# A change to a kernel

A Trainium2 kernel in raw Bass. Each change is traced through the code before it is run; then its result is given, and at the end why.

## The inputs

From the reference program:

~~~python
D_MODEL = 2048
BATCH = 1
SEQ = 256
DEPTH = 1
DEC_BATCH = 8
DEC_SEQ = 16
PAST_LEN = 128
CHUNK = 64
HEAD_DIM = 128
A_HEADS = 8
A_LEFT_CHUNKS = 8
A_WINDOW = A_LEFT_CHUNKS * CHUNK
REL_CLIP = 128
B_HEADS = 8
FOX_QBLOCK = 128
A_WIDTH = A_HEADS * HEAD_DIM
B_WIDTH = B_HEADS * HEAD_DIM
PEER_HEADS = 8
PEER_NKEYS = 128
PEER_EXPERTS = PEER_NKEYS * PEER_NKEYS
PEER_TOPK = 16
PEER_QDIM = 256
PEER_HALF = PEER_QDIM // 2
PEER_TOK_BLOCK = 64
FORGET_BIAS_INIT = 3.0
EPS = 1e-6
IN_SPLITS = (A_WIDTH, A_WIDTH, A_WIDTH, B_WIDTH, B_WIDTH, B_WIDTH, B_HEADS, D_MODEL, D_MODEL)
IN_WIDTH = sum(IN_SPLITS)
ATT_SCALE = HEAD_DIM ** -0.5
kernel_name = "hybrid_stream_chunkband_fox_peer_step"
_drawn_inputs = setup_inputs
def setup_inputs(seed: int = 0) -> dict:
    key = jax.random.key(seed)
    ks = jax.random.split(key, 24)
    nrm = lambda k, shape, scale: jax.random.normal(k, shape, jnp.float32) * scale
    la = min(A_WINDOW, PAST_LEN)
    return {
        "x_prompt": nrm(ks[0], (BATCH, SEQ, D_MODEL), 1.0),
        "x_sample": nrm(ks[1], (DEC_BATCH, DEC_SEQ, D_MODEL), 1.0),
        "cache_a_k": nrm(ks[2], (DEPTH, DEC_BATCH, la, A_HEADS, HEAD_DIM), 1.0),
        "cache_a_v": nrm(ks[3], (DEPTH, DEC_BATCH, la, A_HEADS, HEAD_DIM), 1.0),
        "cache_b_k": nrm(ks[4], (DEPTH, DEC_BATCH, PAST_LEN, B_HEADS, HEAD_DIM), 1.0),
        "cache_b_v": nrm(ks[5], (DEPTH, DEC_BATCH, PAST_LEN, B_HEADS, HEAD_DIM), 1.0),
        "cache_b_lf": jax.nn.log_sigmoid(FORGET_BIAS_INIT + nrm(ks[6], (DEPTH, DEC_BATCH, PAST_LEN, B_HEADS), 1.0)),
        "ln1": 1.0 + nrm(ks[7], (DEPTH, D_MODEL), 0.02),
        "w_in": nrm(ks[8], (DEPTH, D_MODEL, IN_WIDTH), D_MODEL ** -0.5),
        "b_f": FORGET_BIAS_INIT + nrm(ks[9], (DEPTH, B_HEADS), 0.5),
        "qn_a": 1.0 + nrm(ks[10], (DEPTH, HEAD_DIM), 0.02),
        "kn_a": 1.0 + nrm(ks[11], (DEPTH, HEAD_DIM), 0.02),
        "qn_b": 1.0 + nrm(ks[12], (DEPTH, HEAD_DIM), 0.02),
        "kn_b": 1.0 + nrm(ks[13], (DEPTH, HEAD_DIM), 0.02),
        "rel_bias": nrm(ks[14], (DEPTH, A_HEADS, 2 * REL_CLIP + 1), 0.1),
        "w_br_a": nrm(ks[15], (DEPTH, A_WIDTH, D_MODEL), A_WIDTH ** -0.5),
        "w_br_b": nrm(ks[16], (DEPTH, B_WIDTH, D_MODEL), B_WIDTH ** -0.5),
        "w_out": nrm(ks[17], (DEPTH, D_MODEL, D_MODEL), D_MODEL ** -0.5),
        "ln2": 1.0 + nrm(ks[18], (DEPTH, D_MODEL), 0.02),
        "w_pq": nrm(ks[19], (DEPTH, D_MODEL, PEER_HEADS * PEER_QDIM), D_MODEL ** -0.5),
        "sub_keys": nrm(ks[20], (DEPTH, 2, PEER_NKEYS, PEER_HALF), PEER_HALF ** -0.5),
        "peer_u": nrm(ks[21], (DEPTH, PEER_EXPERTS, D_MODEL), D_MODEL ** -0.5),
        "peer_v": nrm(ks[22], (DEPTH, PEER_EXPERTS, D_MODEL), PEER_HEADS ** -0.5),
    }
def setup_inputs(seed=0):
    import zlib
    import numpy as np
    out = dict(_drawn_inputs(seed))
    spreads = {}
    factors = {'ln1': 2.809, 'qn_a': 6.964, 'qn_b': 5.464, 'kn_b': 2.753, 'rel_bias': 3.186, 'ln2': 4.038}
    for name, (base, spread) in spreads.items():
        noise = np.random.default_rng([zlib.crc32(name.encode()), seed]).standard_normal(out[name].shape)
        drawn = base * np.exp(spread * noise) if base else spread * noise
        out[name] = __import__('jax').numpy.asarray(drawn.astype(out[name].dtype))
    for name, factor in factors.items():
        out[name] = (out[name] * factor).astype(out[name].dtype)
    return out
~~~

## The kernel

This version passes the check below. Parts that the changes do not touch are left out, as marked.

~~~python
from contextlib import ExitStack
import concourse.bass as bass
from concourse import mybir
F32 = mybir.dt.float32
U32 = mybir.dt.uint32
ALU = mybir.AluOpType
ACT = mybir.ActivationFunctionType
AX = mybir.AxisListType.X
P = 128
D = 2048
KT = D // P
TT = 3
T = TT * P
CW = 512
HC = CW // P
NCH = D // CW
KP = 4
NP = KT // KP
HEADS = 8
# ... lines 20 to 22 left out
SQ = P // STREAMS
# ... lines 24 to 36 left out
ATT_SCALE = float(P) ** -0.5
# ... lines 38 to 40 left out
CHUNKS = 6 * GROUPS + 5 * NCH
GATES, OUT, PQ = 6 * GROUPS, 6 * GROUPS + 3 * NCH, 6 * GROUPS + 4 * NCH
class Count:
    def __init__(self, sem, by=1):
        self.sem, self.value, self.by = sem, 0, by
# ... lines 46 to 48 left out
class Place:
# ... lines 50 to 56 left out
    def next(self, halves, i):
        steps = []
        for _ in range(halves):
            tau, half = divmod(self.halves + self.in_pass, 2)
            steps.append((tau if i is None else i * PASS_TURNS + tau, half))
            if i is None:
# ... lines 63 to 68 left out
class Front:
    def __init__(self, sem, name, tiles, chunk0, streams):
        self.tiles, self.n, self.tokens, self.chunk0, self.streams = tiles, len(tiles), len(tiles) * P, chunk0, streams
# ... lines 72 to 77 stand in the diff
        self.turned = sem(f"turned_{name}")
        self.placed = sem(f"placed_{name}")
        self.lfb_ready = sem(f"lfb_ready_{name}")
# ... lines 81 to 110 left out
    def after(self, c, s=NP - 1):
# ... lines 112 to 122 left out
def build(nc, a):
    with ExitStack() as ctx:
        def sb(name, shape, dt=F32):
            return ctx.enter_context(nc.sbuf_tensor(name, shape, dt))
        def sem(name):
            return ctx.enter_context(nc.semaphore(name))
        xTr = sb("xTr", [P, KT, 2 * P])
        xTs = sb("xTs", [P, KT, P])
# ... lines 131 to 154 left out
        gains = sb("gains", [P, 4, P])
        ln1s = sb("ln1s", [P, KT])
        bfs = sb("bfs", [P, HEADS])
        wf = sb("wf", [P, KT, HEADS])
        lf = sb("lf", [P, TT, HEADS])
        lfw = sb("lfw", [P, 2, TT, HEADS])
        clf = sb("clf", [P, HEADS, STREAMS])
        subT = sb("subT", [P, 2, P])
        ssq = sb("ssq", [P, 2, TT])
        rstd = sb("rstd", [P, 2, TT])
        nwork = sb("nwork", [P, TT])
# ... lines 166 to 169 left out
        eidx = sb("eidx", [P, TT, SLOTS], U32)
        gates = sb("gates", [P, TT, SLOTS])
# ... lines 172 to 175 left out
        ps = ctx.enter_context(nc.psum_tensor("ps", [P, 8, CW], F32))
# ... lines 177 to 180 left out
        cij = pwork[:, 896:1152].bitcast(U32).rearrange("p (s k) -> p s k", s=2)
        cijf = pwork[:, 1152:1408].rearrange("p (s k) -> p s k", s=2)
        bmax = pwork[:, 1408:1416]
# ... lines 184 to 192 stand in the diff
        biasS_loaded = sem("biasS_loaded")
# ... lines 194 to 206 stand in the diff
        cache_loaded = [sem("ck_loaded"), sem("cv_loaded")]
        best_ready = sem("best_ready")
        gate_exp = sem("gate_exp")
# ... lines 210 to 214 left out
        S = Front(sem, "s", (2,), 0, True)
        R = Front(sem, "r", (0, 1), CHUNKS, False)
        def lay(F, xT, att, y, h, mixed, xn2, prob):
            F.xT, F.h = xT, h
            F.yT = y.rearrange("p (s j n) -> p s j n", s=2, j=HEADS)
# ... lines 220 to 239 left out
        S.junk, R.junk = rows[:, 0, :], work[:, 0:D]
        xTs_flat = xTs[:, :, :].rearrange("p k n -> p (k n)")
        xTr_flat = xTr[:, :, :].rearrange("p k n -> p (k n)")
# ... lines 243 to 245 left out
        ER = Experts(sem, "r", 0, 2 * TURNS, [wflat[:, n, :] for n in range(NP)], [rows[:, n, :] for n in range(4)])
        block = ctx.enter_context(nc.Block())
        @block.sync
        def _(sp):
            def chunk(n, pieces):
                for s, (w, k0, col) in enumerate(pieces):
                    sp.wait_ge(piece_done, NP * n + s + 1)
                    if not isinstance(n, int):
                        sp.sem_inc(sp_turn, 1)
                    src = w[k0 * P:(k0 + KP) * P, bass.ds(col, CW)].rearrange("(k p) c -> p k c", p=P)
                    sp.dma_start(wring[:, s, :, :], src).then_inc(w_loaded[s], 16)
# ... lines 257 to 263 stand in the diff
                    br, g = G // GROUPS, G % GROUPS
                    for c in range(3):
                        chunk(c0 + 3 * G + c, full(a["w_in"], (3 * br + c) * WIDTH + g * CW))
                with sp.Fori(0, NCH) as i:
                    n = i * 3 + (c0 + GATES)
                    chunk(n, full(a["w_in"], GCOL + i * CW))
                    chunk(n + 1, full(a["w_in"], GCOL + D + i * CW))
                    chunk(n + 2, [(a["w_br_a"], 0, i * CW), (a["w_br_a"], KP, i * CW),
                                  (a["w_br_b"], 0, i * CW), (a["w_br_b"], KP, i * CW)])
                sp.wait_ge(F.y_copied, 2 * HEADS)
                sp.wait_ge(F.v_stored, 16 * 2 * GROUPS * F.n)
                sp.dma_start(F.h, a["x"][F.tiles[0] * P:(F.tiles[-1] + 1) * P, :].rearrange("(t p) d -> p t d", p=P)
                             ).then_inc(F.x_again, 16)
                with sp.Fori(0, NCH) as i:
                    chunk(i + (c0 + OUT), full(a["w_out"], i * CW))
                sp.wait_ge(F.mixed, F.n * NCH)
                sp.dma_start(ln2b, a["ln2"].partition_broadcast(P)).then_inc(F.ln2_loaded, 16)
                with sp.Fori(0, NCH) as i:
                    chunk(i + (c0 + PQ), full(a["w_pq"], i * CW))
            sp.wait_ge(ES.v_free, len(ES.vrow) + SLOTS)
            sp.dma_start(a["y"][2 * P:T, :], hs[:, :]).then_inc(y_stored, 16)
            for t in range(2):
                sp.wait_ge(ER.v_free, len(ER.vrow) + SLOTS * (t + 1))
                sp.dma_start(a["y"][t * P:(t + 1) * P, :], R.h[:, t, :]).then_inc(y_stored, 16)
            sp.wait_ge(y_stored, 16 * TT)
        @block.gpsimd
        def _(pool):
            order = Count(made)
            def link(ins):
                order.inc(ins)
                pool.wait_ge(made, order.value)
# ... lines 295 to 297 left out
            for dst, src in ((bfs[:, :], a["b_f"].partition_broadcast(P)),
                             (wf[:, :, :], a["w_f"].rearrange("p (k h) -> p k h", k=KT)),
                             (clf[:, :, :], a["clf"].rearrange("p (h b) -> p h b", h=HEADS)),
                             (subT[:, :, :], a["subT"].rearrange("p (s n) -> p s n", s=2)),
                             (gains[:, 0, :], a["qn_a"].partition_broadcast(P)),
                             (gains[:, 1, :], a["kn_a"].partition_broadcast(P)),
# ... lines 304 to 312 stand in the diff
            link(select(tri[:, :], ALU.is_ge, 0, [[1, P]], -1, 0.0))
            link(pool.memset(stri[:, :], 1.0))
            link(select(stri[:, :], ALU.is_gt, 0, [[-1, P]], 1, 0.0))
            starts, ends = [[-SQ, STREAMS], [0, SQ]], [[SQ, STREAMS], [0, SQ]]
            link(pool.tensor_copy(triB[:, :], tri[:, :]))
            link(select(triB[:, :].rearrange("p (b n) -> p b n", b=STREAMS), ALU.is_ge, 0, starts, 1, 0.0))
            link(pool.tensor_scalar_mul(ntri[:, :], tri[:, :], -1.0))
            link(pool.tensor_scalar_mul(ntriB[:, :], triB[:, :], -1.0))
            link(pool.iota(iota16[:, :], pattern=[[1, TOPK]], base=0, channel_multiplier=0,
                           allow_small_or_imprecise_dtypes=True))
            link(pool.memset(maskC[:, :], 0.0))
            link(select(maskC[:, :], ALU.is_ge, 0, [[-1, P]], 1, MASKED))
            link(pool.tensor_copy(maskO[:, :], maskC[:, :]))
            link(select(maskO[:, :].rearrange("p (b n) -> p b n", b=STREAMS), ALU.is_gt, SQ, ends, -1, MASKED))
            assert order.value == CONSTS
            for w, rel in enumerate(("relC", "relD")):
                pool.dma_start(biasS[:, w, :, :], a[rel].rearrange("p (h n) -> p h n", h=HEADS)
                               ).then_inc(biasS_loaded, 16)
            def load_caches(G):
# ... lines 332 to 334 left out
                for sm, dst, src, used in ((cache_loaded[0], ckT, a[k], S.st_done), (cache_loaded[1], cv, a[w], S.y_done)):
                    if G:
                        pool.wait_ge(used, HC * G)
# ... lines 338 to 343 stand in the diff
            select(own, ALU.is_gt, SQ, [[0, HEADS]] + ends, -1, MASKED).then_inc(masksS_ready, 1)
            for G in range(2 * GROUPS):
                if G:
                    load_caches(G)
                br, cols = "ab"[G // GROUPS], slice((G % GROUPS) * CW, (G % GROUPS + 1) * CW)
                pool.wait_ge(S.head_normed, 2 * G + 2)
# ... lines 350 to 357 stand in the diff
                               ).then_inc(biasR_loaded, 16)
            pool.wait_ge(biasR_loaded, 32)
            select(biasR[:, 1, :, CHUNK:P], ALU.is_ge, -CHUNK, [[0, HEADS], [0, P - CHUNK]], 1,
                   MASKED).then_inc(masksR_ready, 1)
            eflat = eidx[:, :, :].rearrange("p t s -> p (t s)")
            def gather(E, table, row, loaded, free, count, col):
                pool.wait_ge(free, count)
                pool.sem_inc(pool_turn, 1)
                pool.indirect_dma_start(row, None, table[:, :], bass.IndirectOffsetOnAxis(ap=col, axis=0)
                                        ).then_inc(loaded, 16)
            def turn(E, tau, at, first=False):
                if not first:
                    pool.wait_ge(E.u_free, tau * TURN)
                    pool.sem_inc(pool_turn, 1)
# ... lines 372 to 402 left out
            pool.wait_ge(S.k_stored, 16 * 2 * GROUPS)
            pool.wait_ge(R.k_stored, 16 * 2 * GROUPS * 2)
            pool.wait_ge(lf_stored, 16)
        @block.tensor
        def _(pe):
            mm = pe.matmul
            sk = dict(skip_group_check=True)
            pe.sem_inc(piece_done, NP)
            def part(F, n, s, src, k0, bank, kt=KT):
                pe.wait_ge(w_loaded[s], (n + 1) * 16)
                for k in range(KP):
                    for t in range(F.n):
                        last = mm(ps[:, bank + t, :], src[:, k0 + k, t * P:(t + 1) * P], wring[:, s, k, :],
                                  start=(k0 + k == 0), stop=(k0 + k == kt - 1))
                last.then_inc(piece_done, 1)
# ... lines 418 to 420 left out
            def turn_tiles(F, u0, ready, done, read, src):
                for t in range(F.n):
# ... lines 423 to 426 left out
                    for j in range(HC):
                        last = pe.transpose(ps[:, 6 + u % 2, j * P:(j + 1) * P], src(t)[:, j * P:(j + 1) * P],
                                            ident[:, :])
                    last.then_inc(done, 1)
            def group(F, G, fill):
                br, H0, n, c0 = G // GROUPS, HC * G, F.n, F.chunk0
                if G == 0:
                    chunk(F, c0 + 3 * G, F.xT, 0)
                    chunk(F, c0 + 3 * G + 1, F.xT, 2)
                if not F.streams:
# ... lines 437 to 449 stand in the diff
                part(F, c0 + 3 * G + 2, 3, F.xT, 3 * KP, F.v_bank)
                turn_tiles(F, 2 * n * G + n, F.head_normed, F.turned, F.placed, lambda t: normed[:, t, :])
# ... lines 452 to 456 left out
                if F.streams:
# ... lines 458 to 460 left out
                def cached_scores(j):
                    if H0 + j:
                        pe.wait_ge(F.st_copied, H0 + j)
                    out = ps[:, 3, 0:P]
                    if br:
                        mm(out, stri[:, :], clfb[:, j, :, :].rearrange("p b n -> p (b n)"), start=True, stop=True)
                    for b in range(STREAMS):
                        last = mm(out[:, b * SQ:(b + 1) * SQ], ckT[:, j, b, :], q_of(j, 0)[:, b * SQ:(b + 1) * SQ],
                                  start=(not br and b == 0), stop=True, **sk)
                    last.then_inc(F.st_done, 1)
                def scores(j):
# ... lines 472 to 474 left out
                    A = ps[:, 4 + j % 2, :]
# ... lines 476 to 485 left out
                    last = None
                    for m, left, right in extra:
                        last = mm(A[:, m * P:(m + 1) * P], left[:, :], right[:, :], start=False, stop=True, **sk)
                    if F.streams:
                        pe.wait_ge(F.st_copied, H + 1)
                        last = mm(A[:, 0:P], cst[:, j % 2, :], ident[:, :], start=False, stop=True, **sk)
                    elif last is None:
                        last = mm(A[:, 3 * P:3 * P + 1], ident[:, :], ident[:, 0:1], start=False, stop=True, **sk)
                    last.then_inc(F.s_done, 1)
                def turn_probs(j):
# ... lines 496 to 499 left out
                    for m in range(F.blocks):
                        last = pe.transpose(ps[:, 6, m * P:(m + 1) * P], F.prob[:, j % 2, m * P:(m + 1) * P],
                                            ident[:, :])
                    last.then_inc(F.pt_done, 1)
                def values(j):
# ... lines 505 to 508 left out
                    Y = ps[:, 7, :]
# ... lines 510 to 513 left out
                    if F.streams:
                        pe.wait_ge(cache_loaded[1], 16 * (G + 1))
                        mm(Y[:, 0:P], vh(0), pt(1), start=True, stop=True, **sk)
                        for b in range(STREAMS):
                            last = mm(Y[:, b * SQ:(b + 1) * SQ], cv[:, j, b, :], pt(0)[:, b * SQ:(b + 1) * SQ],
                                      start=False, stop=True, **sk)
                    else:
                        mm(Y[:, 0:P], vh(0), pt(0), start=True, stop=True, **sk)
                        mm(Y[:, P:2 * P], vh(0), pt(1), start=False, stop=True, **sk)
                        last = mm(Y[:, P:2 * P], vh(1), pt(2), start=False, stop=True, **sk)
                    last.then_inc(F.y_done, 1)
                def score(j):
                    if F.streams:
# ... lines 527 to 531 left out
                for j in range(HC):
                    turn_probs(j)
                    if j + 2 < HC:
                        if F.streams:
                            cached_scores(j + 2)
                    fill()
                    values(j)
# ... lines 539 to 552 stand in the diff
                for G in range(2 * GROUPS):
                    pieces = iter([(c, s) for c in range(2) for s in range(NP)])
                    def fill():
                        c, s = next(pieces)
                        part(F, c0 + 3 * (G + 1) + c, s, F.xT, KP * s, 2 * c)
                    group(F, G, fill)
                    assert next(pieces, None) is None
                pe.wait_ge(F.y_copied, 2 * HEADS)
                pe.wait_ge(F.pt_copied, 2 * HEADS)
                def gates_and_branches(i, filled=False):
                    g0 = c0 + GATES
                    read = 3 * n * 2 * GROUPS
                    if not filled:
                        pe.wait_ge(F.mix_read, i * (2 * n) + n)
                        chunk(F, i * 3 + g0, F.xT, 0)
# ... lines 568 to 575 left out
                    for t in range(n):
                        pe.wait_ge(F.mixed, i * n + t + 1)
                        pe.wait_ge(F.m_placed, i * n + t + 1)
                        for j in range(HC):
                            last = pe.transpose(ps[:, 6 + t % 2, j * P:(j + 1) * P], stage[:, t, j * P:(j + 1) * P],
                                                ident[:, :])
                        last.then_inc(F.m_turned, 1)
# ... lines 583 to 590 left out
                for t in range(n):
                    pe.wait_ge(F.xn2_ready, t + 1)
                    for q in range(KT // HC):
# ... lines 594 to 596 left out
                        for j in range(HC):
                            last = pe.transpose(ps[:, 6 + c % 2, j * P:(j + 1) * P],
                                                F.xn2[:, t, (q * HC + j) * P:(q * HC + j + 1) * P], ident[:, :])
                        last.then_inc(F.n_turned, 1)
                pe.wait_ge(F.n_placed, n * KT // HC)
                pe.wait_ge(F.h_ready, n * NCH)
                def keys(i):
                    turn_tiles(F, n * i, F.pq_read, F.pq_turned, F.pq_placed, lambda t: stage[:, t, :])
                    for t in range(n):
# ... lines 606 to 609 left out
                        for j in range(HC):
                            last = mm(ps[:, 4 + u % 2, j * P:(j + 1) * P], F.pqT[:, j, t * P:(t + 1) * P],
                                      subT[:, j % 2, :], start=(j == 0), stop=True, **sk)
                        last.then_inc(F.key_done, 1)
# ... lines 614 to 620 left out
            front(S)
            front(R)
        @block.scalar
        def _(act):
            roots = [0]
            def root(v):
                roots[0] += 1
                act.wait_ge(ss_ready, roots[0])
                act.activation(v, v, ACT.Sqrt).then_inc(root_done, 1)
            def expert_gelu(E, tau):
                act.wait_ge(E.u_free, tau * TURN + (TURN + len(E.urow)))
                if not (isinstance(tau, int) and tau == 0):
                    act.wait_ge(E.acts_ready, tau)
# ... lines 634 to 653 stand in the diff
                    return ps[:, bank, :].rearrange("p (j n) -> p j n", j=HC)
                def place(u0, dst, turned, placed):
                    for t in range(n):
# ... lines 657 to 659 left out
                def scale(t):
                    return rstd[:, 0, t0 + t:t0 + t + 1]
                for G in range(2 * GROUPS):
                    H0, br, cols = HC * G, "ab"[G // GROUPS], slice((G % GROUPS) * CW, (G % GROUPS + 1) * CW)
                    for c in range(2):
                        act.wait_ge(piece_done, F.after(3 * G + c))
                        for t in range(n):
# ... lines 667 to 669 left out
                            act.activation(stage[:, t, :], ps[:, 2 * c + t, :], ACT.Copy, scale=scale(t)
                                           ).then_inc(F.proj_read, 1)
                        if c:
                            place(2 * n * G, F.qT, F.turned, F.placed)
# ... lines 674 to 681 stand in the diff
                        act.wait_ge(F.v_stored, 16 * n * G)
                    for t in range(n):
                        act.activation(F.v[:, t, :], ps[:, F.v_bank + t, :], ACT.Copy, scale=scale(t)).then_inc(F.proj_read, 1)
                    place(2 * n * G + n, F.kT, F.turned, F.placed)
                    if not F.streams:
                        act.wait_ge(F.head_normed, 2 * n * (G + 1))
# ... lines 688 to 693 stand in the diff
                        if F.streams:
                            act.wait_ge(F.st_done, H0 + j + 1)
                            act.activation(cst[:, j % 2, :], ps[:, 3, 0:P], ACT.Copy).then_inc(F.st_copied, 1)
                    def exps(j):
                        act.wait_ge(F.max_ready, H0 + j + 1)
                        for w, (m, k) in enumerate(F.segments):
                            x = F.prob[:, j % 2, m * P:(m + k) * P]
                            last = act.activation(x, x, ACT.Exp, bias=nmax[:, j % 2, w:w + 1],
                                                  accum_out=rowsum[:, j % 2, w:w + 1])
                        last.then_inc(F.exp_done, 1)
                    def copy_probs(j):
                        act.wait_ge(F.pt_done, H0 + j + 1)
                        act.activation(F.probT[:, j % 2, :], ps[:, 6, 0:F.blocks * P], ACT.Copy
                                       ).then_inc(F.pt_copied, 1)
                    def copy_y(j):
                        H = H0 + j
                        act.wait_ge(F.y_done, H + 1)
                        act.activation(F.yT[:, H // HEADS, H % HEADS, :], ps[:, 7, 0:F.tokens], ACT.Copy
# ... lines 712 to 716 left out
                    for j in range(HC):
                        copy_probs(j)
                        if j + 2 < HC:
                            copy_cached(j + 2)
                        copy_y(j)
# ... lines 722 to 727 stand in the diff
                        act.wait_ge(F.mix_read, i * (2 * n) + n * (s + 1))
                        for t in range(n):
                            act.activation(F.gate[:, s, t, :], ps[:, 2 * s + t, :], ACT.Sigmoid, scale=scale(t)
# ... lines 731 to 741 left out
                for t in range(n):
                    act.activation(F.junk, F.h[:, t, :], ACT.Square, accum_out=ssq[:, 1, t0 + t:t0 + t + 1]
# ... lines 744 to 767 left out
                for i in range(NCH):
                    act.wait_ge(piece_done, F.after(PQ + i))
                    for t in range(n):
                        if i:
                            act.wait_ge(F.pq_turned, n * (i - 1) + t + 1)
                        act.activation(stage[:, t, :], ps[:, 2 * (i % 2) + t, :], ACT.Copy).then_inc(F.pq_read, 1)
                    keys(i)
                    experts(2)
            def gate_exps(k):
# ... lines 777 to 782 stand in the diff
                for tau, half in streams_place.next(halves, i):
                    if half:
                        expert_gelu(ES, tau)
            streams_place = Place()
            front(R, stream_turns)
# ... lines 788 to 798 left out
        def _(dve):
# ... lines 800 to 804 left out
            def link(ins):
                step(ins)
                settle()
            def root(dst, src, work_, width):
                link(dve.tensor_scalar(src, src, 1.0 / width, EPS, ALU.mult, ALU.add))
                dve.reciprocal(dst, src).then_inc(ss_ready, 1)
                roots.value += 1
                dve.wait_ge(root_done, roots.value)
                link(dve.tensor_tensor(work_, dst, dst, ALU.mult))
                link(dve.tensor_tensor(work_, work_, src, ALU.mult))
                link(dve.tensor_scalar(work_, work_, -0.5, 1.5, ALU.mult, ALU.add))
                link(dve.tensor_tensor(dst, dst, work_, ALU.mult))
# ... lines 817 to 843 stand in the diff
                    br, g, H0 = G // GROUPS, G % GROUPS, HC * G
                    for c in range(2):
                        for t in range(n):
# ... lines 847 to 852 left out
                            elif F is R:
                                dve.wait_ge(S.key_done, NCH)
                            link(dve.tensor_tensor(normed[:, t, :], stage[:, t, :], stage[:, t, :], ALU.mult))
                            link(dve.tensor_reduce(hss[:, t, :], normed[:, t, :].rearrange("p (j n) -> p j n", j=HC),
                                                   AX, ALU.add))
                        root(hrs[:, 0:n, :], hss[:, 0:n, :], hnw[:, 0:n, :], P)
                        for t in range(n):
                            for j in range(HC):
                                blk = slice(j * P, (j + 1) * P)
                                last = dve.scalar_tensor_tensor(normed[:, t, blk], stage[:, t, blk],
# ... lines 863 to 873 stand in the diff
                                last = dve.tensor_copy(F.lfb[:, t, j, :],
                                                       lf[:, t0 + t, h:h + 1].to_broadcast([P, P]))
                            if F.streams:
                                last = dve.tensor_copy(clfb[:, j, :, :],
                                                       clf[:, h, :].unsqueeze(2).to_broadcast([P, STREAMS, SQ]))
                        last.then_inc(F.lfb_ready, 1)
                    elif G == 0:
                        dve.wait_ge(masksS_ready if F.streams else masksR_ready, 1)
                    def bias(j):
# ... lines 883 to 886 left out
                        A, X = ps[:, 4 + j % 2, :], F.prob[:, j % 2, :]
# ... lines 888 to 896 left out
                        elif F.streams:
                            step(dve.tensor_copy(X[:, 0:P], A[:, 0:P]))
                            dve.tensor_tensor(X[:, P:2 * P], A[:, P:2 * P], maskO[:, :], ALU.add).then_inc(F.biased, 1)
# ... lines 900 to 911 left out
                    def norm(j):
                        dve.wait_ge(F.exp_done, H0 + j + 1)
                        X = F.prob[:, j % 2, :]
                        link(dve.reciprocal(rinv[:, j % 2, :n], rowsum[:, j % 2, :n]))
                        for w, (m, k) in enumerate(F.segments):
                            x = X[:, m * P:(m + k) * P]
                            last = dve.tensor_scalar(x, x, rinv[:, j % 2, w:w + 1], None, ALU.mult)
                        last.then_inc(F.p_ready, 1)
                    bias(0)
                    bias(1)
# ... lines 922 to 924 left out
                    bias(2)
                    norm(2)
                    experts(HALVES[G][3])
# ... lines 928 to 933 stand in the diff
                        dve.wait_ge(piece_done, i * (3 * NP) + F.after(GATES + 2, 2 * s + 1))
                        for t in range(n):
                            dve.tensor_tensor(F.gate[:, s, t, :], ps[:, 2 * s + t, :], F.gate[:, s, t, :], ALU.mult
                                              ).then_inc(F.prod_ready, 1)
                    for t in range(n):
                        dve.wait_ge(F.prod_ready, i * (2 * n) + 2 * n)
                        dve.wait_ge(F.m_placed, i * n + t + 1)
                        dve.tensor_tensor(stage[:, t, :], F.gate[:, 0, t, :], F.gate[:, 1, t, :], ALU.add
                                          ).then_inc(F.mixed, 1)
                    dve.sem_inc(F.mix_read, 2 * n)
                    experts(2, i)
                dve.wait_ge(F.x_again, 16)
                for i in range(NCH):
                    dve.wait_ge(piece_done, F.after(OUT + i))
                    for t in range(n):
                        ht = F.h[:, t, i * CW:(i + 1) * CW]
                        dve.tensor_tensor(ht, ps[:, 2 * (i % 2) + t, :], ht, ALU.add).then_inc(F.h_ready, 1)
# ... lines 951 to 954 left out
                for t in range(n):
                    dve.scalar_tensor_tensor(F.xn2[:, t, :], F.h[:, t, :], rstd[:, 1, t0 + t:t0 + t + 1], ln2b,
                                             ALU.mult, ALU.mult).then_inc(F.xn2_ready, 1)
# ... lines 958 to 973 left out
            def pick(F, k, cand_at, onehot_at):
# ... lines 975 to 996 left out
                def places():
                    link(dve.tensor_copy(bmax[:, :], best[:, :, 0]))
                    dve.tensor_tensor(best, best, bmax[:, :].unsqueeze(2).to_broadcast([P, PH, TOPK]),
                                      ALU.subtract).then_inc(best_ready, 1)
# ... lines 1001 to 1016 left out
                def finish():
# ... lines 1018 to 1023 left out
                    dve.tensor_tensor(best, best, bsum[:, :].unsqueeze(2).to_broadcast([P, PH, TOPK]),
                                      ALU.mult).then_inc(picked, 1)
# ... lines 1026 to 1033 left out
            def expert_acts(E, tau):
                dve.wait_ge(E.gelu_done, tau)
                dve.wait_ge(E.v_free, tau * TURN + (len(E.vrow) - TURN))
                dve.tensor_tensor(acts[:, :], gelu[:, :], gflat[:, bass.ds(tau * TURN + (E.first - TURN), TURN)],
                                  ALU.mult).then_inc(E.acts_ready, 1)
                dve.wait_ge(E.acts_ready, tau)
            def add_row(E, tau, s, h):
# ... lines 1041 to 1043 left out
                dve.scalar_tensor_tensor(h, E.vrow[s], acts[:, s:s + 1], h, ALU.mult, ALU.add).then_inc(E.v_free, 1)
            def expert_turn(E, tau, xn, h, first=False, slots=range(TURN)):
# ... lines 1046 to 1048 left out
                for s in slots:
                    u, per = s % NU, TURN // NU
                    dve.wait_ge(E.u_loaded[u], tau * (16 * per) + 16 * (s // NU + 1))
                    dve.scalar_tensor_tensor(E.urow[u], E.urow[u], 1.0, xn, ALU.mult, ALU.mult,
                                             accum_out=dots[:, s:s + 1]).then_inc(E.u_free, 1)
                    if not first:
                        add_row(E, tau, s, h)
            def last_rows(E, tau, h):
# ... lines 1057 to 1062 stand in the diff
                if k < 2 * NCH and k % 2 == 0:
                    dve.wait_ge(S.key_read, k // 2 + 1)
                stage_()
            dve.sem_inc(ES.u_free, len(ES.urow))
            dve.sem_inc(ES.v_free, len(ES.vrow))
            streams_place = Place()
            def stream_turns(halves, i=None):
                for tau, half in streams_place.next(halves, i):
                    expert_turn(ES, tau, S.xn2[:, 0, :], S.h[:, 0, :], first=streams_place.first(tau),
                                slots=range(half * TURN // 2, (half + 1) * TURN // 2))
            front(R, stream_turns)
            dve.wait_ge(R.key_read, 2 * NCH)
            first, second = xTr_flat[:, 0:D], xTr_flat[:, D:2 * D]
            stages = pick(R, 1, first, second)
# ... lines 1077 to 1081 left out
            dve.sem_inc(ER.u_free, len(ER.urow))
            last_rows(ES, TURNS, S.h[:, 0, :])
            dve.sem_inc(ER.v_free, len(ER.vrow))
# ... lines 1085 to 1093 left out
            for s in range(TURN):
                dve.wait_ge(ER.u_loaded[s], 16 * (TURNS + 1))
                dve.scalar_tensor_tensor(ER.urow[s], ER.urow[s], 1.0, R.xn2[:, 1, :], ALU.mult, ALU.mult,
                                         accum_out=dots[:, s:s + 1]).then_inc(ER.u_free, 1)
# ... lines 1098 to 1101 left out
def kernel(x_prompt, x_sample, cache_a_k, cache_a_v, cache_b_k, cache_b_v, cache_b_lf, ln1, w_in, b_f,
# ... lines 1103 to 1150 left out
    S = TT * P - P
# ... lines 1152 to 1160 left out
~~~

## The check

Each version is built for the chip and then run in the instruction-level simulator with its race detector on. The run must end, and the outputs must be finite and agree with the reference within bounds. A version can fail by a data race, a semaphore race, a deadlock, NaN or inf, wrong values, a read of memory that it has not written, or a refusal by the build. The simulator fills memory that was never written with NaN and refuses most reads of bytes that still belong to an earlier tile. The race detector takes semaphore waits and drains, with what follows from them, as order. Queue order serves between TensorE's matmuls and transposes, except in the row-tile case below; on another engine it does not order a compute instruction's write after an earlier compute instruction's read, whatever the distance. It also counts as data races, when nothing orders them, two engines on one PSUM bank and 32-partition quadrant, reads included; two matmuls from different row tiles of one tiling mode into one bank and quadrant; and two Pool instructions in which different Q7 cores both read or both write the same 16 partitions, the cores being counted from each operand's start partition. A wait on an engine's compute instruction covers its earlier compute instructions. Most reads of SBUF or PSUM bytes last written under another tensor's name are refused, padding included.

## Change 1, to the kernel above

~~~diff
--- before.py
+++ after.py
@@ -72,6 +72,16 @@
         self.v_bank = 1 if streams else 0
         self.blocks = 2 if streams else 3
         self.segments = [(0, 2)] if streams else [(0, 1), (1, 2)]
+        self.own = slice(tiles[0], tiles[-1] + 1)
+        self.x_loaded = sem(f"x_loaded_{name}")
+        self.xT_loaded = sem(f"xT_loaded_{name}")
+        self.x_squared = sem(f"x_squared_{name}")
+        self.rstd_ready = sem(f"rstd_ready_{name}")
+        self.f_done = sem(f"f_done_{name}")
+        self.z_each = sem(f"z_each_{name}")
+        self.z_ready = sem(f"z_ready_{name}")
+        self.z_steps = sem(f"z_steps_{name}")
+        self.lf_ready = sem(f"lf_ready_{name}")
         self.xT_scaled = sem(f"xT_scaled_{name}")
         self.proj_read = sem(f"proj_read_{name}")
         self.head_normed = sem(f"head_normed_{name}")
@@ -184,9 +194,6 @@
         bsum = pwork[:, 1416:1424]
         w_loaded = [sem(f"w_loaded{s}") for s in range(NP)]
         piece_done = sem("piece_done")
-        x_loaded = sem("x_loaded")
-        xTs_loaded = sem("xTs_loaded")
-        xTr_loaded = sem("xTr_loaded")
         small_loaded = sem("small_loaded")
         ln1_loaded = sem("ln1_loaded")
         made = sem("made")
@@ -194,13 +201,6 @@
         biasR_loaded = sem("biasR_loaded")
         masksS_ready = sem("masksS_ready")
         masksR_ready = sem("masksR_ready")
-        x_squared = sem("x_squared")
-        rstd_ready = sem("rstd_ready")
-        f_done = sem("f_done")
-        z_each = sem("z_each")
-        z_ready = sem("z_ready")
-        z_steps = sem("z_steps")
-        lf_ready = sem("lf_ready")
         lf_stored = sem("lf_stored")
         ss_ready = sem("ss_ready")
         root_done = sem("root_done")
@@ -257,7 +257,7 @@
             def full(w, col):
                 return [(w, KP * s, col) for s in range(NP)]
             sp.dma_start(ln1s[:, :], a["ln1"]).then_inc(ln1_loaded, 16)
-            sp.dma_start(xTs[:, :, :], a["xTs"].rearrange("p (k n) -> p k n", k=KT)).then_inc(xTs_loaded, 16)
+            sp.dma_start(xTs[:, :, :], a["xTs"].rearrange("p (k n) -> p k n", k=KT)).then_inc(S.xT_loaded, 16)
             for F in (S, R):
                 c0 = F.chunk0
                 for G in range(2 * GROUPS):
@@ -304,9 +304,7 @@
                              (gains[:, 2, :], a["qn_b"].partition_broadcast(P)),
                              (gains[:, 3, :], a["kn_b"].partition_broadcast(P))):
                 pool.dma_start(dst, src).then_inc(small_loaded, 16)
-            pool.dma_start(S.h, a["x"][2 * P:T, :].rearrange("(t p) d -> p t d", p=P)).then_inc(x_loaded, 16)
-            pool.dma_start(R.h, a["x"][0:2 * P, :].rearrange("(t p) d -> p t d", p=P)).then_inc(x_loaded, 16)
-            pool.dma_start(xTr[:, :, :], a["xTr"].rearrange("p (k n) -> p k n", k=KT)).then_inc(xTr_loaded, 16)
+            pool.dma_start(S.h, a["x"][2 * P:T, :].rearrange("(t p) d -> p t d", p=P)).then_inc(S.x_loaded, 16)
             link(pool.memset(ident[:, :], 0.0))
             link(select(ident[:, :], ALU.not_equal, 0, [[-1, P]], 1, 1.0))
             link(pool.memset(tri[:, :], 1.0))
@@ -338,6 +336,8 @@
                     pool.dma_start(dst, src[:, lo:lo + half].rearrange("p (j b n) -> p j b n", j=HC, b=STREAMS)
                                    ).then_inc(sm, 16)
             load_caches(0)
+            pool.dma_start(R.h, a["x"][0:2 * P, :].rearrange("(t p) d -> p t d", p=P)).then_inc(R.x_loaded, 16)
+            pool.dma_start(xTr[:, :, :], a["xTr"].rearrange("p (k n) -> p k n", k=KT)).then_inc(R.xT_loaded, 16)
             pool.wait_ge(biasS_loaded, 32)
             own = biasS[:, 1, :, :].rearrange("p h (b n) -> p h b n", b=STREAMS)
             link(select(own, ALU.is_ge, 0, [[0, HEADS]] + starts, 1, MASKED))
@@ -350,8 +350,6 @@
                 pool.dma_start(a[f"k_{br}"][2 * P:T, cols], normed[:, 0, :]).then_inc(S.k_stored, 16)
                 pool.wait_ge(S.proj_read, 3 * G + 3)
                 pool.dma_start(a[f"v_{br}"][2 * P:T, cols], S.v[:, 0, :]).then_inc(S.v_stored, 16)
-            pool.wait_ge(lf_ready, 1)
-            pool.dma_start(a["lf"].rearrange("(t p) h -> p t h", p=P), lf[:, :, :]).then_inc(lf_stored, 16)
             pool.wait_ge(S.h_ready, NCH)
             for w, rel in enumerate(("relL", "relD")):
                 pool.dma_start(biasR[:, w, :, :], a[rel].rearrange("p (h n) -> p h n", h=HEADS)
@@ -437,13 +435,13 @@
                     pe.wait_ge(F.proj_read, 3 * n * G + n)
                 part(F, c0 + 3 * G + 2, 0, F.xT, 0, F.v_bank)
                 part(F, c0 + 3 * G + 2, 1, F.xT, KP, F.v_bank)
-                if F.streams and G == 0:
-                    forget_gate()
+                if G == 0:
+                    forget_gate(F)
                 if G:
                     pe.wait_ge(F.pt_copied, H0)
                     pe.wait_ge(F.y_copied, H0)
                 else:
-                    pe.wait_ge(z_ready, 1)
+                    pe.wait_ge(F.z_ready, 1)
                     pe.wait_ge(made, CONSTS)
                 turn_tiles(F, 2 * n * G, F.head_normed, F.turned, F.placed, lambda t: normed[:, t, :])
                 part(F, c0 + 3 * G + 2, 2, F.xT, 2 * KP, F.v_bank)
@@ -539,14 +537,14 @@
                     if j + 2 < HC:
                         scores(j + 2)
                         fill()
-            def forget_gate():
-                pe.wait_ge(R.xT_scaled, 1)
-                for t in range(TT):
-                    src = xTr[:, :, t * P:(t + 1) * P] if t < 2 else xTs[:, :, :]
+            def forget_gate(F):
+                pe.wait_ge(small_loaded, 16 * 8)
+                for t in range(F.n):
+                    col = (F.tiles[0] + t) * HEADS
                     for k in range(KT):
-                        last = mm(ps[:, 7, t * HEADS:(t + 1) * HEADS], src[:, k, :], wf[:, k, :],
+                        last = mm(ps[:, 7, col:col + HEADS], F.xT[:, k, t * P:(t + 1) * P], wf[:, k, :],
                                   start=(k == 0), stop=(k == KT - 1))
-                last.then_inc(f_done, 1)
+                last.then_inc(F.f_done, 1)
             def front(F):
                 n, c0 = F.n, F.chunk0
                 pe.wait_ge(F.xT_scaled, 1)
@@ -634,20 +632,22 @@
                 act.activation(gelu[:, :], dots[:, :], ACT.Gelu).then_inc(E.gelu_done, 1)
             act.sem_inc(S.m_placed, S.n)
             act.sem_inc(R.m_placed, R.n)
-            act.wait_ge(x_loaded, 32)
-            for t in range(TT):
-                src = R.h[:, t, :] if t < 2 else S.h[:, 0, :]
-                act.activation(S.junk, src, ACT.Square, accum_out=ssq[:, 0, t:t + 1]).then_inc(x_squared, 1)
-                act.wait_ge(x_squared, t + 1)
-            root(rstd[:, 0, :])
-            act.wait_ge(rstd_ready, 1)
-            def log_sigmoid():
-                act.wait_ge(z_ready, 1)
-                act.activation(lfw[:, 1, :, :], lfw[:, 0, :, :], ACT.Abs).then_inc(z_steps, 1)
-                act.wait_ge(z_steps, 1)
-                act.activation(lfw[:, 1, :, :], lfw[:, 1, :, :], ACT.Exp, scale=-1.0).then_inc(z_steps, 1)
-                act.wait_ge(z_steps, 2)
-                act.activation(lfw[:, 1, :, :], lfw[:, 1, :, :], ACT.Ln, bias=1.0).then_inc(z_steps, 1)
+            def prepare(F):
+                act.wait_ge(F.x_loaded, 16)
+                for t in range(F.n):
+                    act.activation(S.junk, F.h[:, t, :], ACT.Square,
+                                   accum_out=ssq[:, 0, F.tiles[t]:F.tiles[t] + 1]).then_inc(F.x_squared, 1)
+                    act.wait_ge(F.x_squared, t + 1)
+                root(rstd[:, 0, F.own])
+                act.wait_ge(F.rstd_ready, 1)
+            def log_sigmoid(F):
+                z, w = lfw[:, 0, F.own, :], lfw[:, 1, F.own, :]
+                act.wait_ge(F.z_ready, 1)
+                act.activation(w, z, ACT.Abs).then_inc(F.z_steps, 1)
+                act.wait_ge(F.z_steps, 1)
+                act.activation(w, w, ACT.Exp, scale=-1.0).then_inc(F.z_steps, 1)
+                act.wait_ge(F.z_steps, 2)
+                act.activation(w, w, ACT.Ln, bias=1.0).then_inc(F.z_steps, 1)
             def front(F, experts):
                 n, t0 = F.n, F.tiles[0]
                 def blocks(bank):
@@ -674,8 +674,8 @@
                         if G and c == 0:
                             experts(HALVES[G - 1][4])
                         root(hrs[:, 0:n, :])
-                        if F is S and G == 0 and c == 0:
-                            log_sigmoid()
+                        if G == 0 and c == 0:
+                            log_sigmoid(F)
                         experts(HALVES[G][c])
                     act.wait_ge(piece_done, F.after(3 * G + 2))
                     if G:
@@ -688,6 +688,11 @@
                         act.wait_ge(F.proj_read, 3 * n * (G + 1))
                         for t in range(n):
                             rows_ = slice((t0 + t) * P, (t0 + t + 1) * P)
+                            if G == 1 and t == 0:
+                                act.wait_ge(S.lf_ready, 1)
+                                act.wait_ge(R.lf_ready, 1)
+                                act.dma_start(a["lf"].rearrange("(t p) h -> p t h", p=P), lf[:, :, :]
+                                              ).then_inc(lf_stored, 16)
                             act.dma_start(a[f"k_{br}"][rows_, cols], normed[:, t, :]).then_inc(F.k_stored, 16)
                             act.dma_start(a[f"v_{br}"][rows_, cols], F.v[:, t, :]).then_inc(F.v_stored, 16)
                     def copy_cached(j):
@@ -722,6 +727,8 @@
                         if j + 2 < HC:
                             experts(HALVES[G][2 + j])
                             exps(j + 2)
+                    if F is S and G == 0:
+                        prepare(R)
                 with act.Fori(0, NCH) as i:
                     for s in range(2):
                         act.wait_ge(piece_done, i * (3 * NP) + F.after(GATES + s))
@@ -777,6 +784,7 @@
                 t = (2, 0, 1)[k]
                 act.wait_ge(best_ready, k + 1)
                 act.activation(gates[:, t, :], gates[:, t, :], ACT.Exp).then_inc(gate_exp, 1)
+            prepare(S)
             front(S, lambda *_: None)
             gate_exps(0)
             def stream_turns(halves, i=None):
@@ -817,27 +825,28 @@
             dve.sem_inc(S.mix_read, 2 * S.n)
             dve.sem_inc(R.mix_read, 2 * R.n)
             dve.wait_ge(ln1_loaded, 16)
-            for F, loaded in ((S, xTs_loaded), (R, xTr_loaded)):
-                dve.wait_ge(loaded, 16)
+            def prepare(F):
+                dve.wait_ge(F.xT_loaded, 16)
                 for k in range(KT):
                     last = dve.tensor_scalar(F.xT[:, k, :], F.xT[:, k, :], ln1s[:, k:k + 1], None, ALU.mult)
                 last.then_inc(F.xT_scaled, 1)
-            dve.wait_ge(small_loaded, 16 * 8)
-            for c in (0, 2):
-                link(dve.tensor_scalar(gains[:, c, :], gains[:, c, :], ATT_SCALE, None, ALU.mult))
-            dve.wait_ge(x_squared, TT)
-            root(rstd[:, 0, :], ssq[:, 0, :], nwork[:, :], D)
-            dve.sem_inc(rstd_ready, 1)
-            def forget_gate():
-                dve.wait_ge(f_done, 1)
-                for t in range(TT):
+                if F is S:
+                    dve.wait_ge(small_loaded, 16 * 8)
+                    for c in (0, 2):
+                        link(dve.tensor_scalar(gains[:, c, :], gains[:, c, :], ATT_SCALE, None, ALU.mult))
+                dve.wait_ge(F.x_squared, F.n)
+                root(rstd[:, 0, F.own], ssq[:, 0, F.own], nwork[:, F.own], D)
+                dve.sem_inc(F.rstd_ready, 1)
+            def forget_gate(F):
+                dve.wait_ge(F.f_done, 1)
+                for t in F.tiles:
                     dve.scalar_tensor_tensor(lfw[:, 0, t, :], ps[:, 7, t * HEADS:(t + 1) * HEADS],
-                                             rstd[:, 0, t:t + 1], bfs[:, :], ALU.mult, ALU.add).then_inc(z_each, 1)
-                dve.wait_ge(z_each, TT)
-                dve.sem_inc(z_ready, 1)
-                dve.wait_ge(z_steps, 3)
-                dve.scalar_tensor_tensor(lf[:, :, :], lfw[:, 0, :, :], 0.0, lfw[:, 1, :, :], ALU.min,
-                                         ALU.subtract).then_inc(lf_ready, 1)
+                                             rstd[:, 0, t:t + 1], bfs[:, :], ALU.mult, ALU.add).then_inc(F.z_each, 1)
+                dve.wait_ge(F.z_each, F.n)
+                dve.sem_inc(F.z_ready, 1)
+                dve.wait_ge(F.z_steps, 3)
+                dve.scalar_tensor_tensor(lf[:, F.own, :], lfw[:, 0, F.own, :], 0.0, lfw[:, 1, F.own, :], ALU.min,
+                                         ALU.subtract).then_inc(F.lf_ready, 1)
             def front(F, experts):
                 n, t0 = F.n, F.tiles[0]
                 for G in range(2 * GROUPS):
@@ -863,11 +872,11 @@
                                                                 hrs[:, t, j:j + 1], gains[:, 2 * br + c, :],
                                                                 ALU.mult, ALU.mult)
                             last.then_inc(F.head_normed, 1)
-                        if F is S and G == 0 and c == 0:
-                            forget_gate()
+                        if G == 0 and c == 0:
+                            forget_gate(F)
                         experts(HALVES[G][c])
                     if br:
-                        dve.wait_ge(lf_ready, 1)
+                        dve.wait_ge(F.lf_ready, 1)
                         for j in range(HC):
                             h = HC * g + j
                             for t in range(n):
@@ -928,6 +937,8 @@
                     bias(3)
                     norm(3)
                     experts(HALVES[G][4])
+                    if F is S and G == 0:
+                        prepare(R)
                 with dve.Fori(0, NCH) as i:
                     experts(2, i)
                     for s in range(2):
@@ -1057,6 +1068,7 @@
                 expert_acts(E, tau)
                 for s in range(TURN):
                     add_row(E, tau, s, h)
+            prepare(S)
             front(S, lambda *_: None)
             dve.wait_ge(made, CONSTS)
             for k, stage_ in enumerate(pick(S, 0, xTs_flat, rows[:, 0, :])):
~~~

### Trace

1. Hunks in order.
 - Front gains `own` and nine semaphores, each now per front; ten shared ones go, so the net growth is 18 - 10 = 8.
 - SP: the xTs load increments `S.xT_loaded`.
 - Pool: `S.h` increments `S.x_loaded`; the `R.h` and `xTr` loads move after `load_caches(0)`; the `lf` store leaves Pool.
 - PE: `forget_gate(F)` runs in G == 0 of both fronts, bank 7, and waits `small_loaded`; `z_ready` becomes per front.
 - ACT: `prepare(F)` and `log_sigmoid(F)` work on slices of ssq, rstd and lfw; `prepare(R)` comes after S's group 0; the `lf` store is issued in R's G == 1.
 - DVE: the same split, with xT scaling, gains, root, forget gate and `F.lf_ready`.

2. Semaphores. The limit is 256 per core by the Trainium skill's overview. The full list is partly left out, so the total cannot be formed. The visible names run to several dozen per front at most, so eight more is a small growth.

3. Loads and counts. `S.x_loaded` receives one DMA, 16, and ACT waits 16. `R.x_loaded` is the same. `S.xT_loaded` gets 16 from SP and `R.xT_loaded` gets 16 from Pool. Does anything before the moved loads wait on R? Pool's constants wait only on `made`, its own count, and `load_caches(0)` skips `wait_ge(used, ...)` because G is 0. The loads are reached.

4. Slices. `S.own` is 2:3 and `R.own` is 0:2. For S, ACT writes `ssq[:, 0, 2:3]`, increments `S.x_squared` to 1, and DVE waits 1. For R, tiles 0 and 1 bring it to 2, and DVE waits 2. `root(rstd[:, 0, F.own], ssq[:, 0, F.own], nwork[:, F.own], D)` has matching shapes [P,1] and [P,2]. ACT applies Sqrt to the same slice of rstd. No column is read before its own root.

5. Does the shared root handshake stay paired? ACT's `roots[0]` and DVE's `roots.value` both count in program order. ACT: prepare(S) is 1, G0 c0 is 2, G0 c1 is 3, prepare(R) is 4, G1 c0 is 5. DVE has prepare(S), the two head roots, then `if F is S and G == 0: prepare(R)` after `norm(3)`, before G1. The sequences agree, including the slice each one touches.

6. Can prepare(R) deadlock? ACT arrives after `copy_y(3)`, and DVE arrives after `norm(3)`. `norm(3)` needs `exps(3)`, issued by ACT before `prepare(R)`. `copy_y(3)` needs PE's `values(3)`, which follows the probabilities that `norm(3)` releases. DVE then waits `R.x_squared` 2, which ACT gives after its two squares; ACT waits `R.rstd_ready`, which DVE gives after the root. PE's next pieces need S.xT and the ring only. No cycle.

7. S forget gate. PE waits `small_loaded` 128, and Pool issues exactly eight DMAs: bfs, wf, clf, subT and four gains. wf is therefore landed. PE writes columns 16:24 of bank 7, and DVE reads `t * HEADS` = 16 to 24. PE then waits `S.z_ready`, which follows `S.z_each` 1, before `turn_tiles`. R writes 0:8 and 8:16, and DVE reads those. Each start=True clears bits over the bank by the Trainium skill's PSUM page, but tile 0's sum is complete when tile 1 starts, so its data stays.

8. Is bank 7 free when R's forget gate writes? Before the change R first touched that bank behind `head_normed`. The last S user is `keys(3)`: with n = 1, u = 3, bank 6 + 1 = 7, read by ACT into pqT and signalled by `S.pq_placed`. The key matmuls read `F.pqT`; the precise wait in the left-out lines is not printed, though that operand needs the last placement. Earlier y and n uses are behind it on ACT. On the R side, `turn_tiles` puts u = 1 in bank 7, and `pe.wait_ge(F.z_ready, 1)` stands ahead of it, after both DVE reads.

9. R group 0 progress. PE does chunks 0 and 1, waits `proj_read` n = 2, does v pieces 0 and 1, then the gate. ACT reads chunk 0 to stage and runs `root(hrs)` with DVE, then waits `R.z_ready`. DVE finishes c = 0 normalisation, then waits `R.f_done`. PE needs nothing from c = 1 here, since the wait of 2 is met by c = 0's two copies. f_done arrives, z_each reaches 2, ACT takes z_steps to 3, and DVE writes lf[0:2]. Both engines call `experts` afterwards, so the stream turns keep their relative place.

10. Log-sigmoid steps. z_steps goes 1, 2, 3 per front, each wait guarded by its own increments, and DVE waits 3 before reading w. Separate semaphores remove a reused threshold between fronts. The lfw slices are disjoint.

11. lf consumers. `dve.wait_ge(F.lf_ready, 1)` precedes lfb: S uses tile 2, R uses tiles 0 and 1. The lf store on ACT waits both `lf_ready` semaphores in R's G == 1, after group 0 of both fronts. It runs once because of `t == 0`. It adds 16 to `lf_stored`, which Pool waits at the end. A DMA issued from ACT is legal by the Trainium skill's DMA page.

12. xTr. DVE scales it in `prepare(R)` after its load, and `R.xT_scaled` gates PE's `front(R)`. The old S forget gate, the only printed S reader of xTr, is gone. S's forget gate does not wait for R now.

13. Aliasing. Could S's group 0 write over `R.h`, or over what `S.junk` = `rows[:, 0, :]` overwrites late? The squares used to come before the front; now they follow group 0's q, k, v and y. The cache and biasS loads were already unordered with the squares, so overlap with those is unlikely in passing code. The arguments of `lay` and the homes of S's att, y and prob are left out, so this cannot be closed. Nothing printed places S's attention data in `R.h` or `rows[:, 0, :]`. Later rewriting of R.h by x_again waits behind `R.y_copied`, which is ACT work after these reads.

14. Junk ordering. Within prepare(R) each square waits `x_squared` before the next overwrites junk. S's prior square was waited the same way. The later pick and Square uses of row 0 follow much later hand-offs.

15. Weighing: handshakes, counts, columns and bank 7 all close on printed lines apart from the hidden S placement wait, which the pqT operand implies. The riskiest new access is ACT's late read of R.h with its junk write into rows[:, 0, :]; the ordering of the read against its load closes at `act.wait_ge(F.x_loaded, 16)`, while the layout is not printed. A pass is forecast, with a data race through a shared buffer as the main alternative.

Verdict before the run: it passes the check (chance of passing: 76 in 100).

### Result

The version passed the check.

## Why change 1 passed

A near version failed with a data race:

~~~text
RaceCondition: Single-core race (core 0)
READ(wf) without proper synchronization with prior op WRITE(wf) that updates small_loaded to 32, but this READ only waited on small_loaded >= 0. The prior op is SDMA packets on SWDGE queue 0 (qPoolDynamic) engines 0,1,2,3,4,5,6,7,8,9,10,11,12,13,14,15 (#1 on engine 0).
Prior Instruction I-696 :  PL DMACopy out=[dt.float32@wf_set:[[128, 128], [1, 128]]] in=[dt.float32@in_w_f_set:[[128, 128], [1, 128]]] queue=qPoolDynamic mode=Copy oob_is_err=True cce_op=AluOpType.bypass single_packet=False ant_dge_precooked=False  update:S[small_loaded]+=16
[cut]
~~~

From that version to this one:

~~~diff
--- before.py
+++ after.py
@@ -539,4 +539,5 @@
                         fill()
             def forget_gate(F):
+                pe.wait_ge(small_loaded, 16 * 8)
                 for t in range(F.n):
                     col = (F.tiles[0] + t) * HEADS
~~~

The delicate place is `forget_gate(S)` on PE, which reads `wf`. Pool loads `wf` as one of eight DMAs on `small_loaded`. The parent gate waited on `R.xT_scaled`, behind the `xTr` load that Pool issued after those eight. The Trainium skill's DMA page makes a semaphore increment land after earlier writes of its SDMA engine, so that chain likely protected `wf`.

The change cuts it. S's gate reads `F.xT`, and `S.xT_scaled` needs only `ln1s` and the `xTs` load, both issued by SP. DVE's own `small_loaded` wait comes after that increment. S also skips the `proj_read` wait, which stands under `if not F.streams:`, so no printed route through `rstd_ready` orders the read.

The line `pe.wait_ge(small_loaded, 16 * 8)` closes this. The near version lacks exactly that line, and its message names READ(wf) against a Pool-queue write that raises `small_loaded` to 32, with the read having waited only for 0. The value 32 fits `wf` as second of the eight. The wait asks 128, the full total, so all eight loads have landed. The message names `wf`, though not the reading instruction, which is likely the gate's matmul. The deciding rule, that a read needs a wait covering the load's completion, is stated by the message and agrees with the DMA page.

The trace in hindsight. The forecast was right. Step 7 decided it: eight DMAs give 128, PE waits for 128, and "wf is therefore landed". It did not say that the old protection through `xTr` had gone, which step 12 touched only as S's forget gate no longer waiting for R. Steps 8 and 13 rested on left-out lines: the wait before the key matmuls, and the arguments of `lay`. Step 2 could not form the semaphore total. The pass settles those doubts for the build and simulator only; behaviour on a chip is not run.

To carry over. When a reader's wait on a late load is replaced by a wait on an earlier load from another queue, list every other operand of that reader and find a wait that covers each one's DMA.
